# A change to a kernel

A Trainium2 kernel in Tile. Each change is traced through the code before it is run; then its result is given, and at the end why.

## The inputs

From the reference program:

~~~python
D_MODEL = 1024
BATCH = 1
SEQ = 256
DEPTH = 1
CHUNK = 64
N_META = 16
Q_BLOCK = 128
SB_HEADS = 8
SB_HEAD_DIM = 64
SB_WIDTH = SB_HEADS * SB_HEAD_DIM
MLA_HEADS = 8
MLA_Q_LORA = 384
MLA_KV_LORA = 256
MLA_NOPE = 64
MLA_ROPE = 32
MLA_V = 64
MLA_WIDTH = MLA_HEADS * MLA_V
ROPE_THETA = 10000.0
N_BRANCH = 2
IN_COLS = 3 * SB_WIDTH + MLA_Q_LORA + MLA_KV_LORA + MLA_ROPE + N_BRANCH * D_MODEL
D_FF = 2816
EPS = 1e-6
NEG_INF = -1e30
PAD_CHUNK_ID = 2 ** 30
N_HEADS = 8
HEAD_DIM = 64
ATTN_WIDTH = N_HEADS * HEAD_DIM
CONV_WIDTH = D_MODEL // 2
CONV_KERNEL = 31
N_EXPERTS = 32
TOP_K = 4
D_EXPERT = D_MODEL
SWIGLU_LIMIT = 7.0
SWIGLU_ALPHA = 1.702
MOE_BLOCK = 128
RMS_EPS = 1e-5
LN_EPS = 1e-5
N_MOD = 6
COL_SIZES = (CONV_WIDTH, CONV_WIDTH,
             ATTN_WIDTH, ATTN_WIDTH, ATTN_WIDTH,
             N_HEADS,
             D_MODEL, D_MODEL)
IN_COLS_2 = sum(COL_SIZES)
_drawn_inputs = setup_inputs
def setup_inputs(seed=0):
    out = dict(first_inputs(seed))
    for name, value in second_inputs(seed + 1).items():
        if name != "x":
            out[name + "_2"] = value
    return out
def setup_inputs(seed=0):
    import zlib
    import numpy as np
    out = dict(_drawn_inputs(seed))
    spreads = {}
    factors = {'ffn1_pre_g': 3.162,
     'ffn1_post_g': 4.167,
     'mix_pre_g': 2.759,
     'b_gate': 7.509,
     'q_norm_g': 8.0,
     'kv_norm_g': 8.0,
     'mix_post_g': 3.677,
     'ffn2_pre_g': 5.335,
     'ffn2_post_g': 7.506,
     'b_ada_2': 3.853,
     'norm1_g_2': 8.0,
     'conv_b_2': 55.12,
     'conv_ln_g_2': 38.978,
     'conv_ln_b_2': 64.0,
     'norm2_g_2': 3.195,
     'b_router_2': 29.313,
     'b_exp_in_2': 23.69,
     'b_exp_out_2': 64.0}
    for name, (base, spread) in spreads.items():
        noise = np.random.default_rng([zlib.crc32(name.encode()), seed]).standard_normal(out[name].shape)
        drawn = base * np.exp(spread * noise) if base else spread * noise
        out[name] = __import__('jax').numpy.asarray(drawn.astype(out[name].dtype))
    for name, factor in factors.items():
        out[name] = (out[name] * factor).astype(out[name].dtype)
    return out
~~~

## The kernel

This version passes the check below. Parts that the changes do not touch are left out, as marked.

~~~python
from contextlib import ExitStack
from itertools import chain, cycle
import numpy as np
import concourse.bass as bass
import concourse.tile as tile
from concourse import mybir
from concourse._compat import with_exitstack
F32 = mybir.dt.float32
F32R = mybir.dt.float32r
U32 = mybir.dt.uint32
I32 = mybir.dt.int32
AF = mybir.ActivationFunctionType
ALU = mybir.AluOpType
AX = mybir.AxisListType
P = 128
NM = 16
TR = 256
T = TR + NM
D = 1024
DC = D // P
DFF = 2816
FC = DFF // P
NE = 32
FIX = 3
SL = 64
NEG = -1e30
SIG, EXP = "sigmoid_and_others", "natural_log_exp_and_others"
WT = 2048
RAW = 5
# ... lines 30 to 37 stand in the diff
    ("ffn1_pre_g", 1024), ("ffn1_post_g", 1024), ("mix_pre_g", 1024), ("b_gate", 2048),
    ("q_norm_g", 384), ("kv_norm_g", 256), ("mix_post_g", 1024), ("ffn2_pre_g", 1024),
    ("ffn2_post_g", 1024), ("c_2", 1024), ("b_ada_2", 6144), ("norm1_g_2", 1024),
    ("conv_w_2", 31 * 512), ("conv_b_2", 512), ("conv_ln_g_2", 512), ("conv_ln_b_2", 512),
# ... lines 42 to 49 left out
_CONST = [("ident", P), ("tri", P), ("utri", P), ("cmask", P), ("iota", P), ("iota2", P), ("half", 2)]
_CCOL = {}
_n = 0
for _name, _size in _CONST:
    _CCOL[_name] = _n
    _n += _size
NCONST = _n
def _constants():
    c = np.zeros((P, NCONST), np.float32)
    i = np.arange(P)
    def put(name, v):
        c[:, _CCOL[name]: _CCOL[name] + v.shape[1]] = v
    put("ident", np.eye(P))
    put("tri", (i[:, None] >= i[None, :]).astype(np.float32))
    put("utri", (i[:, None] < i[None, :]).astype(np.float32))
    put("cmask", np.where(i[None, :] <= i[:, None], 0.0, NEG))
    put("iota", np.tile((i % SL)[None, :], (P, 1)))
    put("half", (i[:, None] // NM == np.array([1, 0])[None, :]).astype(np.float32))
    put("iota2", np.tile(i[None, :], (P, 1)))
    return c
def _rope_tables():
    pos = np.concatenate([np.arange(NM, T), np.arange(NM)]).astype(np.float32)
    inv = (np.float32(10000.0) ** (-np.arange(16, dtype=np.float32) / np.float32(16))).astype(np.float32)
    ang = (pos[None, :] * inv[:, None]).astype(np.float32)
    cos, sin = np.cos(ang), np.sin(ang)
    return np.concatenate([np.tile(cos, (8, 1)), np.tile(np.concatenate([-sin, sin]), (4, 1))], axis=1).astype(np.float32)
def _tiles(f):
# ... lines 77 to 79 left out
    def ffn(n):
        wg, wu, wd = (f[f"{n}_w_{x}"][0] for x in ("gate", "up", "down"))
        for g in range(FC // 2):
            yield cut(wg, 0, 8, 256 * g, 256 * g + 256)
            yield cut(wu, 0, 8, 256 * g, 256 * g + 256)
            if g >= ADA0:
                yield next(ada)
        for g in range(4):
            for k0, k1 in ((0, 8), (8, 16), (16, 22)):
                yield cut(wd, k0, k1, 256 * g, 256 * g + 256)
                if k0 == 0 and g <= ADA0 or k0 == 8 and g < ADA0 - 3:
                    yield next(ada)
# ... lines 92 to 95 left out
    gates = [cut(w, 0, 8, 2208 + 256 * g, 2208 + 256 * g + 256) for g in range(8)]
    yield from gates[:4]
# ... lines 98 to 108 left out
    yield from gates[4:]
# ... lines 110 to 118 left out
    pad = np.zeros((D, P - 8), np.float32)
# ... lines 120 to 131 left out
_DENSE = {
    "ffn1_w_gate": (D, DFF), "ffn1_w_up": (D, DFF), "ffn1_w_down": (DFF, D), "w_in": (D, 4256),
    "w_uq": (384, 8, 96), "w_ukv": (256, 8, 128), "w_sb_o": (512, D), "w_mla_o": (512, D), "w_out": (D, D),
    "ffn2_w_gate": (D, DFF), "ffn2_w_up": (D, DFF), "ffn2_w_down": (DFF, D), "w_ada_2": (D, 6144),
    "w_in_2": (D, 4616), "w_conv_out_2": (512, D), "w_attn_out_2": (512, D), "w_out_2": (D, D),
    "w_router_2": (D, NE),
}
_SHAPES = [t.shape[1:] for t in _tiles({n: np.broadcast_to(np.float32(0), (1,) + s) for n, s in _DENSE.items()})]
class K:
    def __init__(self, ctx, tc, a):
        nc = self.nc = tc.nc
        self.tc, self.a, self.ctx = tc, a, ctx
        self.cp = ctx.enter_context(tc.tile_pool(name="const", bufs=1, reuse_waits="tile"))
        self.wp = ctx.enter_context(tc.tile_pool(name="w", bufs=1, reuse_waits="tile"))
        self.pp = ctx.enter_context(tc.tile_pool(name="ps", bufs=1, space=bass.MemoryType.PSUM))
        cp = self.cp
        self.n_tile = 0
        self.places = cycle([self.raw])
# ... lines 150 to 155 left out
        self.con = cp.tile([P, NCONST], F32, name="con")
# ... lines 157 to 162 left out
        self.ahead.append(self.next_raw())
        load_x(5, 8)
        nc.sync.dma_start(out=self.par[:, DC:], in_=a["par"][:, DC:])
        nc.sync.dma_start(out=self.con, in_=a["con"])
# ... lines 167 to 173 left out
        self.eps5 = filled("eps5", 1e-5)
        self.mod = cp.tile([P, 48], F32, name="mod")
        self.gm = cp.tile([P, 2, DC], F32, name="gm")
        self.ident = self.const("ident")
# ... lines 178 to 184 left out
    def const(self, name):
        n = dict(_CONST)[name]
        return self.con[:, _CCOL[name]:_CCOL[name] + n]
    def psum(self):
        return self.pp.tile([P, 512], F32, tag="ps", name="ps", bufs=3)
    def psum2(self):
        return self.pp.tile([P, 512], F32, tag="at", name="at", bufs=5)
    def special(self, name, **kw):
# ... lines 193 to 195 left out
        if self.tables != name:
            t = self.nc.scalar.preload_act_table_set(name).ins
# ... lines 198 to 200 left out
        i = self.nc.scalar.activation(**kw).ins
        self.tc.add_manual_dep(i, self.preload, dep, reason="tables")
        self.specials.append(i.name)
    in_order = False
    def load(self, src, kc, n, parts=1, t=None):
        if t is None:
            t = next(self.places)()
        v = t[:, :kc * n].rearrange("p (k n) -> p k n", k=kc)
        q = -(-kc // parts)
        for i in range(0, kc, q):
            with self.tc.issue_after(self.last_load) if self.in_order else ExitStack():
                self.last_load = self.nc.sync.dma_start(out=v[:, i:i + q], in_=src[:, i:i + q]).ins
# ... lines 213 to 220 left out
    def split(self, v, pool=None):
# ... lines 222 to 225 left out
        for c in (slice(0, q), slice(q, kc)):
# ... lines 227 to 234 left out
            parts.append((wh, wl))
        return lambda k, s: tuple(w[:, k % q, s] for w in parts[k // q])
    def weight(self):
        w = self.split(self.ahead.pop(0) if self.ahead else self.next_raw())
        for _ in range(self.per_tile):
# ... lines 240 to 244 left out
    def chain(self, ps, lhs, rhs, kc, first=True, last=True):
# ... lines 246 to 262 left out
    def rstd_of(self, pool, r, ps, n, width, eps):
        if r is None:
            r = pool.tile([P, T], F32, tag="rstd", name="rstd", bufs=1)
        self.special(EXP, out=r[:, :n], in_=ps[:, :n], func=AF.Ln, scale=1.0 / width, bias=eps)
        self.special(EXP, out=r[:, :n], in_=r[:, :n], func=AF.Exp, scale=-0.5)
        return r[:, :n]
    def squares(self, pool, chunk, nch, n, tag="sq"):
        ps = self.psum2()
        for c in range(nch):
            sq = pool.tile([P, T], F32, tag=tag, name="sq", bufs=4)
# ... lines 273 to 301 left out
    def evacuate(self, pool, ps, out, gain, c, nch, sums, half=1.0):
        self.nc.vector.tensor_scalar(out=out, in0=ps, scalar1=gain, scalar2=half, op0=ALU.mult, op1=ALU.mult)
        self.square(pool, ps, c, nch, sums)
    def square(self, pool, x, c, nch, sums, by_token=False):
        nc = self.nc
        acc, total = sums
# ... lines 308 to 312 left out
        sq = pool.tile([P, T], F32, tag="sq1", name="sq1", bufs=2)[:, :n]
# ... lines 314 to 326 left out
    def opening(self, products, r, n, m, eps, gain, xh, xl, uh, ul, prev=None, shift=None):
        nc, xT = self.nc, self.xT
        with self.tc.tile_pool(name="open", bufs=1, reuse_waits="tile") as pool:
            if prev is not None:
                n0, total = prev
                rp = self.rstd_of(pool, pool.tile([P, T], F32, name="rp"), total, n0, D, self.eps6)
            sums = self.psum2()
            for c in range(DC):
# ... lines 335 to 342 left out
                sq = pool.tile([P, T], F32, tag="sq", name="sq", bufs=3)[:, :n]
# ... lines 344 to 385 left out
        ps = k.psum()
        nc.tensor.matmul(ps, lhsT=k.ones_r, rhs=ah, start=True, stop=False)
        nc.tensor.matmul(ps, lhsT=k.ones_r, rhs=al, start=False, stop=True)
# ... lines 389 to 393 left out
def ffn(k, name, n, ada, prev=None):
    nc, tc = k.nc, k.tc
    with tc.tile_pool(name=name, bufs=1, reuse_waits="tile") as fp:
# ... lines 397 to 403 left out
        for g in range(FC // 2):
# ... lines 405 to 410 left out
            for b in range(2):
                sg = fp.tile([P, T], F32, tag="sg", name="sg", bufs=3)[:, :n]
                if g == 0:
                    pg, pu = (ps[b][:, :n] for ps in (pgs, pus))
                    x = fp.tile([P, T], F32, tag="sg", name="xg", bufs=3)[:, :n]
# ... lines 416 to 430 left out
        for g in range(4):
            pss = [k.psum() for _ in range(2)]
# ... lines 433 to 442 left out
def stick_breaking(k, mp, qz, kT, vn, yh, yl):
    nc, psum = k.nc, k.psum2
    tri, ones = k.const("tri"), k.ones
# ... lines 446 to 479 left out
        at = {}
# ... lines 481 to 486 left out
        py = psum()
# ... lines 488 to 496 left out
        ps = k.psum()
        k.chain(ps[:m, :ncol], lambda j: (uh[:, j, o:o + m], ul[:, j, o:o + m]), lambda j: w(j, slice(0, ncol)), nk)
        nc.scalar.activation(out=vn[:m, b, col:col + ncol], in_=ps[:m, :ncol], func=AF.Copy)
def mixer1(k, prev):
    nc, tc, psum, xT = k.nc, k.tc, k.psum, k.xT
    with ExitStack() as es:
        mp = es.enter_context(tc.tile_pool(name="m1", bufs=1, reuse_waits="tile"))
# ... lines 504 to 512 left out
        def gates(i):
# ... lines 514 to 521 left out
        with ExitStack() as sb:
# ... lines 523 to 528 left out
            pss = [p() for p in (k.psum, k.psum2) for _ in range(2)]
# ... lines 530 to 584 left out
def latent(k, mp, lp, uh, ul, mh, ml):
# ... lines 586 to 605 left out
        ps = psum()
# ... lines 607 to 658 left out
    with tc.tile_pool(name="mla1", bufs=1, reuse_waits="tile") as tp:
# ... lines 660 to 662 left out
        for c in range(4):
# ... lines 664 to 684 left out
            for i, (r, o, a, b) in enumerate(((P, 0, 0, 256), (P, 128, 256, 384), (2 * NM, 0, 384, 640))):
                for j, pT in enumerate(pTs):
                    v = slice((2 * c + j) * 64, (2 * c + j) * 64 + 64)
                    t = nc.tensor.matmul(py[64 * j:64 * j + 64, o:256], lhsT=v2[:r, i, v], rhs=pT[:r, a:b], start=(i == 0), stop=(i == 2)).ins
# ... lines 689 to 691 left out
def softmax(k, ps, p, st, blocks, scale, row=None):
# ... lines 693 to 698 left out
    for tb, (o, w) in enumerate(blocks):
        k.special(EXP, out=p[:, o:o + w], in_=ps[:, o:o + w], func=AF.Exp, scale=scale,
                             bias=st[:, tb:tb + 1], accum_out=st[:, 2 + tb:3 + tb])
    nc.vector.reciprocal(out=st[:, 2:4], in_=st[:, 2:4])
    for tb, (o, w) in enumerate(blocks):
# ... lines 704 to 708 left out
def modulation(k):
    nc, mod = k.nc, k.mod
    b0 = _PCOL["b_ada_2"]
    nc.vector.tensor_tensor(out=mod, in0=mod, in1=k.par[:, b0:b0 + 48], op=ALU.add)
    for i, (n, s) in enumerate((("norm1_g_2", 8), ("norm2_g_2", 32))):
        g0 = _PCOL[n]
        nc.vector.scalar_tensor_tensor(out=k.gm[:, i], in0=mod[:, s:s + 8], scalar=1.0, in1=k.par[:, g0:g0 + 8],
                                       op0=ALU.add, op1=ALU.mult)
def mixer2(k, prev):
    nc, tc, psum, xT = k.nc, k.tc, k.psum, k.xT
    with tc.tile_pool(name="m2", bufs=1, reuse_waits="tile") as mp:
# ... lines 720 to 729 left out
        with ExitStack() as es:
# ... lines 731 to 736 left out
            ws = [k.weight() for _ in range(2)]
            pss = [p() for p in (k.psum, k.psum2) for _ in range(2)]
            with tc.tile_pool(name="x2", bufs=1, reuse_waits="tile") as xp:
                xh = xp.tile([P, DC, TR + 2], F32R, name="xh")
                xl = xp.tile([P, DC, TR + 2], F32R, name="xl")
                k.split_act(k.mod[:, 0:DC].unsqueeze(2).to_broadcast([P, DC, 2]), xh[:, :, TR:], xl[:, :, TR:])
                r = k.opening([(ws[i // 2], i % 2, pss[i][:, :TR + 2]) for i in range(4)], r, TR, TR, k.eps5,
                              lambda c: k.gm[:, 0, c:c + 1], xh, xl, uh, ul, prev, shift=lambda c: k.mod[:, c:c + 1])
            for i, ps in enumerate(pss):
                nc.vector.tensor_copy(out=col[:, i:i + 1], in_=ps[:, TR:TR + 1])
                nc.vector.tensor_tensor(out=ap[:, i, 30:], in0=ps[:, :TR], in1=r, op=ALU.mult)
                nc.scalar.activation(out=ap[:, i, 30:], in_=ap[:, i, 30:], func=AF.Identity, bias=col[:, i:i + 1])
            for g in range(2):
                w = k.weight()
                for b in range(2):
                    ps = psum()
                    k.chain(ps[:, :TR], k.cols(w, b), rhs, DC)
                    s = mp.tile([P, T], F32, tag="sg", name="sgate", bufs=2)
# ... lines 755 to 765 left out
            with tc.tile_pool(name="fox", bufs=1, reuse_waits="tile") as fp:
# ... lines 767 to 769 left out
            for g in range(8):
                w = k.weight()
                if g % 2 and len(k.first) < EARLY:
                    k.first.append(expert_tile(k, 0, len(k.first), k.early[len(k.first)]))
# ... lines 774 to 789 left out
            r = k.rstd_of(mp, None, k.squares(mp, lambda c: ac[:, c], 4, TR), TR, 512, k.eps5)
            branch(k, gt, 0, yh, yl, halves=(1,))
            for c in range(4):
                nc.vector.scalar_tensor_tensor(out=ac[:, c], in0=ac[:, c], scalar=k.pcol("conv_ln_g_2", c), in1=r,
                                               op0=ALU.mult, op1=ALU.mult)
                s = mp.tile([P, T], F32, tag="sg", name="ssig", bufs=2)
                k.special(SIG, out=s[:, :TR], in_=ac[:, c], func=AF.Sigmoid, bias=k.pcol("conv_ln_b_2", c))
# ... lines 797 to 801 left out
        lg, cb = [k.psum2() for _ in range(3)], k.cp.tile([P, NE], F32, name="cb")
        ps, sh = psum(), k.y[:, 0:4].rearrange("p c (b t) -> p (c b) t", b=2)
        nc.vector.tensor_copy(out=sh, in_=k.mod[:, 24:32].unsqueeze(2).to_broadcast([P, DC, P]))
        for c in range(DC):
            nc.tensor.matmul(ps[:, :NE], lhsT=sh[:, c], rhs=wr[:, c], start=(c == 0), stop=(c == DC - 1))
        nc.vector.tensor_tensor(out=cb, in0=ps[:, :NE], in1=k.par[:, NPAR - NE:], op=ALU.add)
        branch(k, gt, 1, ch, cl, uh, ul)
        bs.close()
        k.ahead = [k.next_raw() for _ in range(4)]
        early_tiles(k, EARLY2)
        for i in range(EARLY, EARLY + EARLY2):
            k.first.append(expert_tile(k, 0, i, k.early[i]))
        sums = mp.tile([P, T], F32, tag="acc2", name="acc2", bufs=1), lg[2]
        for g in range(4):
            w = k.weight()
            for b in range(2):
# ... lines 818 to 820 left out
                nc.vector.scalar_tensor_tensor(out=xT[:, j, :TR], in0=ps[:, :TR], scalar=k.mod[:, 16 + j:17 + j],
# ... lines 822 to 824 left out
                for i in range(max(j - 1, 0), j + (j == DC - 1)):
                    ps = k.psum2()
                    for tb in range(2):
                        x = k.y[:, i, tb * P:tb * P + P]
                        nc.tensor.matmul(lg[tb][:, :NE], lhsT=x, rhs=wr[:, i], start=(i == 0), stop=(i == DC - 1))
                        nc.tensor.transpose(ps[:, tb * P:tb * P + P], x, k.ident)
                    nc.scalar.activation(out=k.y[:, i], in_=ps[:, :TR], func=AF.Copy)
    return lg, cb
def forgetting(k, fp, uh, ul, yh, yl):
# ... lines 834 to 843 left out
    ps = psum()
# ... lines 845 to 849 left out
    k.special(EXP, out=e, in_=e, func=AF.Ln, bias=1.0)
# ... lines 851 to 856 left out
    ps = psum()
    for tb in range(2):
# ... lines 859 to 873 left out
    cmask = k.const("cmask").unsqueeze(1).to_broadcast([P, 2, P])
    for c in range(4):
        py, pTs = psum(), []
        for j in range(2):
# ... lines 878 to 881 left out
            for tb, (o, w) in enumerate(blocks):
# ... lines 883 to 885 left out
            nc.vector.tensor_tensor(out=d, in0=d, in1=cmask, op=ALU.add)
            for tb, (o, w) in enumerate(blocks):
# ... lines 888 to 892 left out
            turned = nc.scalar.activation(out=pT, in_=ps[:, 0:384], func=AF.Copy).ins
            pTs.append(pT)
        for tb in range(2):
            for j, pT in enumerate(pTs):
                v = slice((2 * c + j) * 64, (2 * c + j) * 64 + 64)
                t = nc.tensor.matmul(py[64 * j:64 * j + 64, tb * P:256], lhsT=vn[:, tb, v], rhs=pT[:, 256 * tb:256 + P * tb],
                                     start=(tb == 0), stop=(tb == 1)).ins
# ... lines 900 to 907 left out
def moe(k, out, scores):
# ... lines 909 to 911 left out
    with ExitStack() as es:
        gp = es.enter_context(tc.tile_pool(name="tok", bufs=1, reuse_waits="tile"))
        h2h = gp.tile([P, 2, D], F32R, name="h2h")
        h2l = gp.tile([P, 2, D], F32R, name="h2l")
        G = gp.tile([P, 2, NE], F32, name="G")
        pos = gp.tile([P, 2, NE], F32, name="pos")
# ... lines 918 to 923 stand in the diff
            w = n * sl
            hot = mp.tile([P, 2, GW * SL], F32R, tag="hot", name="hot", bufs=1)
            io = k.const("iota")[:, :SL] if sl == SL else k.const("iota2")
            for tb in range(2):
                t = nc.vector.tensor_tensor(out=hot[:, tb, :w].rearrange("p (n s) -> p n s", n=n),
                                            in0=io.unsqueeze(1).to_broadcast([P, n, sl]),
# ... lines 930 to 955 stand in the diff
            gs = mp.tile([P, 1], F32, tag="gs", name="gs", bufs=1)
            nc.vector.tensor_copy(out=gs, in_=ps[:, 511:512])
# ... lines 958 to 969 stand in the diff
                    for m in range(2):
                        o = pss[0][m * SL:m * SL + SL] if half else pss[m]
                        mm(o, lhsT=x(2 * q + j), rhs=w[:, 2 * j + m], start=(q == 0 and j == 0), stop=(q == 3 and j == 1))
            def banks():
                return [psum() for _ in range(1 if half else 2)]
# ... lines 975 to 981 stand in the diff
                for ps in pss:
                    t = mp.tile([P, 512], F32, tag="hs", name="hs", bufs=2)
                    nc.scalar.activation(out=t, in_=ps, func=AF.Copy)
                    hs.append(t)
                for t in hs:
                    ps = psum2()
# ... lines 988 to 1013 stand in the diff
            turn(1, pss)
            if last:
                gs = yield "third"
                C = yield
                for q in range(4):
                    yield last(q, chunk, gs, C)
                return
            pss = banks()
            for q in range(4):
                product(pss, chunk, w(8 + q), q)
            gs = yield "third"
            if half:
                ys = [mp.tile([P, 512], F32R, tag=f"y{m}", name=f"y{m}", bufs=1) for m in range(2)]
                for m, t in enumerate(ys):
                    h, l = (slice(SL * i, SL * i + SL) for i in (m, 1 - m))
                    nc.scalar.activation(out=t[h], in_=pss[0][h], func=AF.Copy, scale=gs[h])
                    nc.vector.scalar_tensor_tensor(out=t[l], in0=pss[0][h], scalar=gs[h], in1=t[h].bitcast(F32),
                                                   op0=ALU.mult, op1=ALU.subtract)
            else:
                ys = [mp.tile([P, 512], F32, tag=f"y{m}", name=f"yf{m}", bufs=1) for m in range(2)]
                for t, ps in zip(ys, pss):
                    nc.scalar.activation(out=t, in_=ps, func=AF.Copy, scale=gs)
            yield lambda c: [(ys[c // 4][:, c % 4 * P:c % 4 * P + P], not half)]
        def terms(c, yc):
            return [(l, C.bitcast(F32) if exact else C) for ys, C in yc for l, exact in ys(c)]
        def add(ps, c):
            for i in range(2):
                x = xT[:, c + i, :TR]
                nc.vector.scalar_tensor_tensor(out=x, in0=ps[:, 256 * i:256 * i + 256], scalar=k.mod[:, 40 + c + i:41 + c + i],
                                               in1=x, op0=ALU.mult, op1=ALU.add)
        def combine(yc):
            for c in range(0, DC, 2):
                ps = psum2()
                for i in range(2):
                    ts = terms(c + i, yc)
                    for j, (l, r) in enumerate(ts):
                        mm(ps[:, 256 * i:256 * i + 256], lhsT=l, rhs=r, start=(j == 0), stop=(j == len(ts) - 1))
                add(ps, c)
        def last_columns(q, u, gs, C, total):
            w = k.load(k.a["last"][q].rearrange("p (k n) -> p k n", k=16), 16, P)
            pss = [psum()]
            pss.append(pss[0] if q < 3 else psum())
            with tc.issue_after(k.outs[q - 2]) if q > 1 else ExitStack():
                for c in range(DC):
                    for m, ps in enumerate(pss):
                        mm(ps[SL * m:SL * m + SL, :P], lhsT=u(c), rhs=w[:, 2 * c + m], start=(c == 0), stop=(c == DC - 1))
            out = psum2()
            z = mp.tile([P, 512], F32R, tag=f"y{q % 2}", name="z", bufs=1)
            for m, ps in enumerate(pss):
                t = z[:, m * P:m * P + P]
                h, l = (slice(SL * i, SL * i + SL) for i in (m, 1 - m))
                nc.scalar.activation(out=t[h], in_=ps[h, :P], func=AF.Copy, scale=gs[h])
                nc.vector.scalar_tensor_tensor(out=t[l], in0=ps[h, :P], scalar=gs[h], in1=t[h].bitcast(F32),
                                               op0=ALU.mult, op1=ALU.subtract)
# ... lines 1068 to 1074 stand in the diff
                    nc.scalar.activation(out=y[:, c], in_=xT[:, c, :TR], func=AF.Copy, scale=k.pcol("final_g_2", c))
        def finish(total=None):
            if total is None:
                total = psum()
                sqs = []
                for c in range(0, DC, 2):
                    sq = mp.tile([P, 2, TR], F32, tag="hs", name="sq", bufs=2)
                    t = nc.scalar.activation(out=sq, in_=xT[:, c:c + 2, :TR], func=AF.Square)
                    sqs.append(sq)
                    if c and c < DC - 2:
                        nc.vector.tensor_tensor(out=sqs[0], in0=sqs[0], in1=sq, op=ALU.add)
                for x in (sqs[0], sq):
                    nc.vector.tensor_tensor(out=x[:, 0], in0=x[:, 0], in1=x[:, 1], op=ALU.add)
                    mm(total[:, :TR], lhsT=k.ones, rhs=x[:, 0], start=(x is not sq), stop=(x is sq))
# ... lines 1089 to 1095 stand in the diff
                    nc.vector.tensor_tensor(out=d, in0=d, in1=r.unsqueeze(1).to_broadcast([P, 2, TR]), op=ALU.mult)
                else:
                    for i in range(c, c + 2):
                        nc.vector.scalar_tensor_tensor(out=y[:, i], in0=xT[:, i, :TR], scalar=k.pcol("final_g_2", i), in1=r,
# ... lines 1100 to 1105 left out
        visits = [(SL, b1[:, 16 * e:16 * e + 16], e, lambda tb, e=e: pos[:, tb, e:e + 1], lambda tb, e=e: G[:, tb, e:e + 1])
                  for e in range(FIX)]
        def start(v, x):
            sl, bias, e, col, gcol = visits[v]
            if v == NE - 1:
                total, k.outs = psum2(), {}
                return expert(x, sl, bias, fixed(v), lambda *a: last_columns(*a, total) or total)
            if isinstance(e, int):
                w = fixed(e)
            else:
                with tc.issue_after(k.last_load):
                    w = at(nc.values_load(e, engines=(mybir.EngineType.SP,), min_val=0, max_val=NE - 1))
            return expert(x, sl, bias, w)
        more = [mp.tile([P, WT], F32, name=f"more{i}") for i in range(MORE)]
        early, more = ([lambda t=t: t for t in x] for x in (k.early, more))
        ring = [k.raw] * RAW + more
        k.places = chain(ring, early, ring, cycle(early + [k.f_place] + ring))
# ... lines 1123 to 1150 stand in the diff
                if v == 0:
                    o = order(k, mp, G, pos, cnt, b1)
                    for i in range(NE - FIX - 1):
                        visits.append((SL, o.b1r[:, i], o.idI[0:1, i:i + 1], lambda tb, i=i: o.posr[:, tb, i:i + 1],
                                       lambda tb, i=i: o.gr[:, tb, i:i + 1]))
                    visits.insert(FULL, (P, o.b1m, o.mI[0:1, 0:1], lambda tb: o.posm[:, tb:tb + 1], lambda tb: o.gm[:, tb:tb + 1]))
                if v + 1 < NE and v + 1 not in xs:
                    fill(v + 1)
                next(gen)
                sl, _, _, col, gcol = visits[v]
# ... lines 1161 to 1166 stand in the diff
                    for total in gen:
# ... lines 1168 to 1174 stand in the diff
        k.tables, k.in_order = "loop", False
        n_more = nc.values_load(nI[0:1, 0:1], min_val=0, max_val=15)
        with tc.For_i(0, n_more, 1) as j:
            e = nc.values_load(eI[0:1, bass.ds(j, 1)], min_val=0, max_val=NE - 1)
            pj = mp.tile([P, 2, 1], F32, tag="pj", name="pj", bufs=1)
            gj = mp.tile([P, 2, 1], F32, tag="gj", name="gj", bufs=1)
            bj = mp.tile([P, 16], F32, tag="bj", name="bj", bufs=1)
# ... lines 1182 to 1188 stand in the diff
                next(gen)
            combine([(gen.send(gs), C)])
            finish()
class Order:
    pass
def order(k, mp, G, pos, cnt, b1):
    v = k.nc.vector
    o = Order()
    n = NE - FIX - 1
    iota = k.const("iota")
# ... lines 1199 to 1201 left out
    k.nc.vector.max(out=m8, in_=cnt[:, FIX:NE - 1])
    k.nc.vector.max_index(out=i8, in_max=m8, in_values=cnt[:, FIX:NE - 1])
    v.tensor_copy(out=m, in_=i8[:, 0:1])
    v.tensor_scalar(out=m, in0=m, scalar1=float(FIX), scalar2=None, op0=ALU.add)
# ... lines 1206 to 1210 left out
    ids = iota[:, FIX:FIX + n]
    v.tensor_scalar(out=hi, in0=ids, scalar1=m, scalar2=None, op0=ALU.is_ge)
    v.tensor_scalar(out=lo, in0=ids, scalar1=m, scalar2=None, op0=ALU.is_lt)
# ... lines 1214 to 1221 stand in the diff
        one = mp.tile([P, 2], F32, name=name + "m")
        row = lambda q: q.unsqueeze(1).to_broadcast([P, 2, q.shape[1]])
        v.tensor_tensor(out=t0[:, :, :n], in0=x[:, :, FIX:FIX + n], in1=row(lo), op=ALU.mult)
        v.tensor_tensor(out=t1[:, :, :n], in0=x[:, :, FIX + 1:FIX + 1 + n], in1=row(hi), op=ALU.mult)
        v.tensor_tensor(out=r, in0=t0[:, :, :n], in1=t1[:, :, :n], op=ALU.add)
        v.tensor_tensor(out=t0, in0=x, in1=row(o.hot), op=ALU.mult)
        k.nc.vector.tensor_reduce(out=one, in_=t0, axis=AX.X, op=ALU.add)
        res += [r, one]
    o.posr, o.posm, o.gr, o.gm = res
# ... lines 1231 to 1233 left out
    t = mp.tile([P, 512], F32, tag="hs", name="b1t", bufs=2)
    col = lambda q: q.unsqueeze(2).to_broadcast([P, q.shape[1], 16])
    tr = t[:, :16 * n].rearrange("p (e f) -> p e f", f=16)
    v.tensor_tensor(out=o.b1r, in0=b[:, FIX:FIX + n], in1=col(lo), op=ALU.mult)
    v.tensor_tensor(out=tr, in0=b[:, FIX + 1:FIX + 1 + n], in1=col(hi), op=ALU.mult)
    v.tensor_tensor(out=o.b1r, in0=o.b1r, in1=tr, op=ALU.add)
    tm = t.rearrange("p (e f) -> p e f", f=16)
# ... lines 1241 to 1252 stand in the diff
    m8 = rp.tile([P, 2, 8], F32, name="m8")
    i8 = rp.tile([P, 2, 8], U32, name="i8")
    idx = rp.tile([P, 2, 4], F32, name="idx")
    g4 = rp.tile([P, 2, 4], F32, name="g4")
    st = rp.tile([P, 4], F32, name="gst")
    for tb in range(2):
# ... lines 1259 to 1266 stand in the diff
    chosen = nc.vector.tensor_reduce(out=M, in_=byj, axis=AX.X, op=ALU.add).ins
    ps = psum()
    mm(ps[:, 0:2 * NE], lhsT=k.const("utri"), rhs=M.rearrange("p b e -> p (b e)"), start=True, stop=False)
    mm(ps[:, NE:2 * NE], lhsT=ones, rhs=M[:, 0], start=False, stop=True)
    nc.vector.scalar_tensor_tensor(out=pos, in0=ps[:, :2 * NE].rearrange("p (b e) -> p b e", b=2), scalar=1.0, in1=M,
                                   op0=ALU.add, op1=ALU.mult)
    nc.vector.tensor_scalar(out=pos, in0=pos, scalar1=-1.0, scalar2=None, op0=ALU.add)
    def h2(tb, after=chosen):
        by = lambda x: x.rearrange("p (c d) -> p c d", c=DC)
        x = k.y[:, :, tb * P:tb * P + P]
        nc.scalar.activation(out=by(h2h[:, tb]), in_=x, func=AF.Copy, scale=rt[:, tb:tb + 1])
        with k.tc.issue_after(after):
            nc.vector.scalar_tensor_tensor(out=by(h2l[:, tb]), in0=x, scalar=rt[:, tb:tb + 1], in1=by(h2h[:, tb].bitcast(F32)),
                                           op0=ALU.mult, op1=ALU.subtract)
    def gates():
        nc.vector.tensor_scalar(out=st[:, 0:2], in0=m8[:, :, 0], scalar1=-1.0, scalar2=None, op0=ALU.mult)
        for tb in range(2):
            k.special(EXP, out=g4[:, tb], in_=m8[:, tb, 0:4], func=AF.Exp, bias=st[:, tb:tb + 1],
# ... lines 1285 to 1287 left out
        nc.vector.tensor_tensor(out=oh, in0=oh, in1=flat(g4), op=ALU.mult)
        nc.vector.tensor_reduce(out=G, in_=byj, axis=AX.X, op=ALU.add)
        ps = psum()
        mm(ps[:, 0:NE], lhsT=ones, rhs=M[:, 0], start=True, stop=False)
        mm(ps[:, 0:NE], lhsT=ones, rhs=M[:, 1], start=False, stop=True)
        nc.vector.tensor_copy(out=cnt, in_=ps[:, :NE])
        ps = psum()
        for tb in range(2):
            nc.tensor.transpose(ps[:NE, tb * P:tb * P + P], G[:, tb], ident)
        nc.vector.tensor_copy(out=GT, in_=ps[:NE, :TR])
    return h2, gates
def overflow(k, mp, G, pos, cnt, o):
    nc = k.nc
    iota = k.const("iota")
# ... lines 1302 to 1304 left out
    ind = mp.tile([P, 512], F32, tag="hs", name="ind", bufs=2).rearrange("p (j e) -> p j e", j=16)
    tmp = mp.tile([P, 512], F32, tag="hs", name="tmp", bufs=2).rearrange("p (j e) -> p j e", j=16)
# ... lines 1307 to 1313 left out
    v.tensor_scalar(out=nb, in0=cnt, scalar1=SL + 0.5, scalar2=None, op0=ALU.is_gt)
    v.tensor_tensor(out=t32, in0=nb, in1=o.hot, op=ALU.mult)
    v.tensor_tensor(out=nb, in0=nb, in1=t32, op=ALU.subtract)
    for m in (2, 3):
        v.tensor_scalar(out=t32, in0=cnt, scalar1=m * SL + 0.5, scalar2=None, op0=ALU.is_gt)
# ... lines 1319 to 1336 left out
    v.tensor_scalar(out=kF, in0=kF, scalar1=1.0, scalar2=float(SL), op0=ALU.add, op1=ALU.mult)
    for tb in range(2):
        pick(posO[:, tb], row(pos[:, tb]))
        v.tensor_tensor(out=posO[:, tb], in0=posO[:, tb], in1=kF, op=ALU.subtract)
        pick(gO[:, tb], row(G[:, tb]))
    return eI, nI, posO, gO
@with_exitstack
def tile_blocks(ctx, tc, a, out):
# ... lines 1345 to 1350 left out
    scores = mixer2(k, prev)
    k.dense.close()
    moe(k, out, scores)
def pack(inputs):
# ... lines 1355 to 1359 left out
    par[:, :NPAR - 1 - NE] = np.concatenate([f[n].reshape(-1, P) for n, _ in _PAR], axis=0).T
# ... lines 1361 to 1363 left out
    arr["con"] = _constants()
    arr["rope"] = _rope_tables().reshape(P, 2, T)
    dense = np.zeros((len(_SHAPES), P, WT), np.float32)
    for i, t in enumerate(_tiles(f)):
# ... lines 1368 to 1373 left out
    arr["b2"] = np.ascontiguousarray(f["b_exp_out_2"][0])
    return arr
def kernel(**inputs):
# ... lines 1377 to 1387 left out
    return np.ascontiguousarray(y.transpose(2, 1, 0)).reshape(1, TR, D)
~~~

## The check

Each version is built for the chip and then run in the instruction-level simulator with its race detector on. The run must end, and the outputs must be finite and agree with the reference within bounds. A version can fail by a data race, a semaphore race, a deadlock, NaN or inf, wrong values, a read of memory that it has not written, or a refusal by the build. The simulator fills memory that was never written with NaN and refuses most reads of bytes that still belong to an earlier tile. Tile gives a tile its slot at its first write; tiles of one tag take their slots in the order in which the code first writes them, while other ready work may be reordered; a deadlock over slots is found when the kernel is built.

## Change 1, to the kernel above

~~~diff
--- before.py
+++ after.py
@@ -30,8 +30,8 @@
 EARLY, EARLY2 = 4, 4
 FULL = 19
 GW = 4
-XB = 2
-MORE = 2
+XB = 5
+MORE = 4
 ADA0 = 5
 AB = 4
 _PAR = [
@@ -918,6 +918,9 @@
         b2, GT = k.f_place()[:NE, :D], k.f_place()[:NE, D:D + TR]
         cnt = gp.tile([P, NE], F32, name="cnt")
         mp = es.enter_context(tc.tile_pool(name="moe", bufs=1, reuse_waits="tile"))
+        places = cycle([mp.tile([P, DC * SL], F32, name=f"x{i}") for i in range(XB)])
+        C = mp.tile([P, TR], F32R, name="C")
+        sg = mp.tile([P, 4, SL], F32, name="sg")
         y = k.y
         b1 = k.par[:, _PCOL["b_exp_in_2"]:_PCOL["b_exp_in_2"] + 16 * NE]
         def gather(src, n, sl=SL, then=None):
@@ -930,26 +933,37 @@
                                             in1=src(tb).unsqueeze(2).to_broadcast([P, n, sl]), op=ALU.is_equal).ins
             if then:
                 then(t)
-            x = mp.tile([P, DC, GW * SL], F32, tag="xg", name="xg", bufs=XB)[:, :, :w]
-            m = 2 if 2 * w <= 512 else 1
+            xs = [next(places) for _ in range(w // SL)]
+            if sl == SL:
+                xs = [x.rearrange("p (c s) -> p c s", c=DC) for x in xs]
+                chunks = [lambda c, x=x: x[:, c] for x in xs]
+            else:
+                xs = [x.rearrange("p (c s) -> p c s", c=DC // 2) for x in xs]
+                chunks = [lambda c: xs[c // (DC // 2)][:, c % (DC // 2)]]
+            def out(js, c, ps):
+                for i in range(m):
+                    for j in js:
+                        nc.scalar.activation(out=chunks[j](c + i), in_=ps[:, i * w + j * sl:i * w + j * sl + sl],
+                                             func=AF.Identity, bias=k.mod[:, 24 + c + i:25 + c + i])
+            m, pss = 2 if 2 * w <= 512 else 1, []
             for c in range(0, DC, m):
                 ps = psum2()
                 for i in range(m):
                     s = slice((c + i) * P, (c + i) * P + P)
                     for j, (h, tb) in enumerate(((h2h, 0), (h2h, 1), (h2l, 0), (h2l, 1))):
                         mm(ps[:, i * w:i * w + w], lhsT=h[:, tb, s], rhs=hot[:, tb, :w], start=(j == 0), stop=(j == 3))
-                for i in range(m):
-                    nc.scalar.activation(out=x[:, c + i], in_=ps[:, i * w:i * w + w], func=AF.Identity,
-                                         bias=k.mod[:, 24 + c + i:25 + c + i])
-            return x
+                out(range(1 if then else n), c, ps)
+                pss.append((c, ps))
+            for c, ps in pss if then else ():
+                out(range(1, n), c, ps)
+            return chunks
         def scatter(col, gcol, sl):
-            hg = mp.tile([P, 2, P], F32, tag="hg", name="hg", bufs=1)
+            hg = k.con[:, _CCOL["tri"]:_CCOL["tri"] + 2 * P].rearrange("p (b s) -> p b s", b=2)
             ps = psum2()
             for tb in range(2):
                 nc.vector.tensor_scalar(out=hg[:, tb], in0=k.const("iota" if sl == SL else "iota2"), scalar1=col(tb),
                                         scalar2=None, op0=ALU.is_equal)
                 nc.tensor.transpose(ps[:, tb * P:tb * P + P], hg[:, tb], ident)
-            C = mp.tile([P, TR], F32R, tag="C", name="C", bufs=1)
             nc.scalar.activation(out=C, in_=ps[:, :TR], func=AF.Copy)
             for tb in range(2):
                 mm(ps[:, 511:512], lhsT=hg[:, tb], rhs=gcol(tb), start=(tb == 0), stop=(tb == 1))
@@ -958,12 +972,6 @@
             return C, gs
         def expert(x, sl, b1, w, last=None):
             half = sl == SL
-            u = [mp.tile([P, DC * SL], F32, tag="u", name="u", bufs=2) for _ in range(1 if half else 2)]
-            if half:
-                u = u[0].rearrange("p (c s) -> p c s", c=DC)
-                us = [u[:, 4 * p:4 * p + 4] for p in range(2)]
-            else:
-                us = [t.rearrange("p (c s) -> p c s", c=4) for t in u]
             chunk = lambda c: us[c // 4][:, c % 4]
             def product(pss, x, w, q):
                 for j in range(2):
@@ -975,7 +983,7 @@
             def first(p):
                 pss = banks()
                 for q in range(4):
-                    product(pss, lambda c: x[:, c], w(4 * p + q), q)
+                    product(pss, x, w(4 * p + q), q)
                 return pss
             def turn(p, pss):
                 hs, pt = [], []
@@ -988,26 +996,32 @@
                     for j in range(4):
                         nc.tensor.transpose(ps[:, j * P:j * P + P], t[:, j * P:j * P + P], ident)
                     pt.append(ps)
-                gu = mp.tile([P, 8, P], F32, tag="gu", name="gu", bufs=1)
+                gu = [mp.tile([P, 4, P], F32, tag=t, name="gu", bufs=b) for t, b in (("gu", 1), ("hs", 2))[:len(pt)]]
                 bias = b1.rearrange("p (m c) -> p c m", m=2)[:, 4 * p:4 * p + 4]
                 if half:
-                    v = gu[:, :4].rearrange("p j (m s) -> p j m s", m=2)
+                    v = gu[0].rearrange("p j (m s) -> p j m s", m=2)
                     nc.vector.tensor_tensor(out=v, in0=pt[0].rearrange("p (j m s) -> p j m s", j=4, m=2),
                                             in1=bias.unsqueeze(3).to_broadcast([P, 4, 2, SL]), op=ALU.add)
                     g, l = v[:, :, 0], v[:, :, 1]
                 else:
                     for m in range(2):
-                        nc.vector.tensor_tensor(out=gu[:, 4 * m:4 * m + 4], in0=pt[m].rearrange("p (j s) -> p j s", j=4),
+                        nc.vector.tensor_tensor(out=gu[m], in0=pt[m].rearrange("p (j s) -> p j s", j=4),
                                                 in1=bias[:, :, m:m + 1].to_broadcast([P, 4, P]), op=ALU.add)
-                    g, l = gu[:, :4], gu[:, 4:]
+                    g, l = gu
                 nc.vector.tensor_scalar(out=g, in0=g, scalar1=7.0, scalar2=None, op0=ALU.min)
-                s = mp.tile([P, 4, sl], F32, tag="s" if half else "hs", name="s", bufs=2)
+                s = sg if half else mp.tile([P, 4, sl], F32, tag="hs", name="s", bufs=2)
                 k.special(SIG, out=s, in_=g, func=AF.Sigmoid, scale=1.702)
                 nc.vector.tensor_scalar(out=l, in0=l, scalar1=-7.0, scalar2=7.0, op0=ALU.max, op1=ALU.min)
                 nc.vector.tensor_tensor(out=s, in0=g, in1=s, op=ALU.mult)
                 nc.vector.scalar_tensor_tensor(out=us[p], in0=l, scalar=1.0, in1=s, op0=ALU.add, op1=ALU.mult)
             pss = first(0)
             yield "first"
+            u = [mp.tile([P, DC * SL], F32, tag=t, name="u", bufs=1) for t in (("u",) if half else ("u", "y1"))]
+            if half:
+                u = u[0].rearrange("p (c s) -> p c s", c=DC)
+                us = [u[:, 4 * p:4 * p + 4] for p in range(2)]
+            else:
+                us = [t.rearrange("p (c s) -> p c s", c=4) for t in u]
             turn(0, pss)
             pss = first(1)
             yield "second"
@@ -1068,7 +1082,7 @@
                 k.outs[q] = mm(out[:, TR * m:TR * m + TR], lhsT=t, rhs=C, start=True, stop=True).ins
             add(out, 2 * q)
             for c in range(2 * q, 2 * q + 2):
-                sq = mp.tile([P, TR], F32, tag="s", name="sq", bufs=2)
+                sq = mp.tile([P, 512], F32, tag="hs", name="sq", bufs=2)[:, :TR]
                 nc.scalar.activation(out=sq, in_=xT[:, c, :TR], func=AF.Square)
                 mm(total[:, :TR], lhsT=k.ones, rhs=sq, start=(c == 0), stop=(c == DC - 1))
                 if c < DC - 2:
@@ -1089,7 +1103,7 @@
                 with tc.issue_after(t.ins):
                     for c in range(DC - 2):
                         nc.scalar.activation(out=y[:, c], in_=xT[:, c, :TR], func=AF.Copy, scale=k.pcol("final_g_2", c))
-            r = k.rstd_of(mp, None, total, TR, D, k.eps5)
+            r = k.rstd_of(mp, sg.rearrange("p c s -> p (c s)"), total, TR, D, k.eps5)
             for c in range(0, DC, 2):
                 d = y[:, c:c + 2]
                 if c < DC - 2:
@@ -1123,28 +1137,21 @@
         xs = {}
         def fill(v):
             if v == FULL:
-                xs[v] = gather(visits[v][3], 1, P)
+                xs[v], = gather(visits[v][3], 1, P)
                 return
             i = v - FIX - (v > FULL)
-            m = min(GW, (FULL if v < FULL else NE) - v)
-            x = gather(lambda tb: o.posr[:, tb, i:i + m], m)
-            for j in range(m):
-                xs[v + j] = x[:, :, j * SL:j * SL + SL]
+            m = min({FULL + 1: 3}.get(v, GW), (FULL if v < FULL else NE) - v)
+            xs.update(enumerate(gather(lambda tb: o.posr[:, tb, i:i + m], m), v))
         with tc.tile_pool(name="route", bufs=1, reuse_waits="tile", side="right") as rp:
-            h2, gates = route(k, rp, *scores, h2h, h2l, G, pos, GT, cnt)
+            h2, gates = route(k, rp, sg, *scores, h2h, h2l, G, pos, GT, cnt)
             h2(0)
-            x = gather(lambda tb: pos[:, tb, 0:FIX], FIX, then=lambda t: h2(1, t))
-            for v in range(FIX):
-                xs[v] = x[:, :, v * SL:v * SL + SL]
+            xs.update(enumerate(gather(lambda tb: pos[:, tb, 0:FIX], FIX, then=lambda t: h2(1, t))))
             gates()
         with tc.block(name="experts", schedule_with_timeline_sim=True):
             yc, pend = [(lambda c: [(b2[:, c * P:c * P + P], True)], GT)], None
             for v in range(NE):
                 gen = start(v, xs.pop(v))
                 next(gen)
-                if v == 1:
-                    with tc.issue_after(k.last_load):
-                        k.last_load = nc.sync.dma_start(out=b2, in_=k.a["b2"]).ins
                 if pend:
                     combine(pend)
                     pend = None
@@ -1161,6 +1168,9 @@
                 C, gs = scatter(col, gcol, sl)
                 next(gen)
                 k.in_order = True
+                if v == 1:
+                    with tc.issue_after(k.last_load):
+                        k.last_load = nc.sync.dma_start(out=b2, in_=k.a["b2"]).ins
                 if v == NE - 1:
                     gen.send(gs)
                     total = gen.send(C)
@@ -1168,7 +1178,7 @@
                         pass
                     finish(total)
                     break
-                pend, yc = yc + [(gen.send(gs), C)], []
+                pend = [(gen.send(gs), C)] + yc * (v == 1)
                 if v == 10:
                     more = overflow(k, mp, G, pos, cnt, o)
         eI, nI, posO, gO = more
@@ -1182,7 +1192,7 @@
             nc.vector.tensor_copy(out=pj, in_=posO[:, :, bass.ds(j, 1)])
             nc.vector.tensor_copy(out=gj, in_=gO[:, :, bass.ds(j, 1)])
             nc.vector.tensor_copy(out=bj, in_=b1[:, bass.ds(e * 16, 16)])
-            x = gather(lambda tb: pj[:, tb], 1)
+            x, = gather(lambda tb: pj[:, tb], 1)
             C, gs = scatter(lambda tb: pj[:, tb], lambda tb: gj[:, tb], SL)
             gen = expert(x, SL, bj, at(e))
             for _ in range(3):
@@ -1214,8 +1224,8 @@
     k.nc.vector.tensor_tensor(out=o.idI, in0=ids[0:1], in1=hi[0:1], op=ALU.add)
     o.hot = mp.tile([P, NE], F32, name="mhot")
     v.tensor_scalar(out=o.hot, in0=iota[:, :NE], scalar1=m, scalar2=None, op0=ALU.is_equal)
-    t0 = mp.tile([P, 2, NE], F32, name="ot0")
-    t1 = mp.tile([P, 2, NE], F32, name="ot1")
+    t = mp.tile([P, 512], F32, tag="hs", name="ot", bufs=2)
+    t0, t1 = (t[:, 64 * i:64 * i + 64].rearrange("p (b e) -> p b e", b=2) for i in range(2))
     res = []
     for name, x in (("pos", pos), ("g", G)):
         r = mp.tile([P, 2, n], F32, name=name + "r")
@@ -1241,12 +1251,13 @@
     v.tensor_tensor(out=tm, in0=b, in1=col(o.hot), op=ALU.mult)
     k.nc.vector.tensor_reduce(out=o.b1m, in_=tm.rearrange("p e f -> p f e"), axis=AX.X, op=ALU.add)
     return o
-def route(k, rp, pl, cb, h2h, h2l, G, pos, GT, cnt):
+def route(k, rp, sg, pl, cb, h2h, h2l, G, pos, GT, cnt):
     nc, psum = k.nc, k.psum
     mm = nc.tensor.matmul
     ident, iota, ones = k.ident, k.const("iota"), k.ones
     rt = k.rstd_of(rp, rp.tile([P, 2], F32, name="rt"), pl[2], 2, D, k.eps5)
-    lg = rp.tile([P, 2, NE], F32, name="lg")
+    lgM = k.const("cmask").rearrange("p (x b e) -> p x b e", x=2, b=2)
+    lg, M = lgM[:, 0], lgM[:, 1]
     for tb in range(2):
         nc.vector.scalar_tensor_tensor(out=lg[:, tb], in0=pl[tb][:, :NE], scalar=rt[:, tb:tb + 1], in1=cb,
                                        op0=ALU.mult, op1=ALU.add)
@@ -1259,8 +1270,7 @@
         nc.vector.max(out=m8[:, tb], in_=lg[:, tb])
         nc.vector.max_index(out=i8[:, tb], in_max=m8[:, tb], in_values=lg[:, tb])
     nc.vector.tensor_copy(out=idx, in_=i8[:, :, 0:4])
-    M = rp.tile([P, 2, NE], F32, name="M")
-    oh = rp.tile([P, 8, NE], F32, name="oh")
+    oh = sg.rearrange("p b (j e) -> p (b j) e", e=NE)
     flat = lambda x: x.rearrange("p b j -> p (b j)").unsqueeze(2).to_broadcast([P, 8, NE])
     byj = oh.rearrange("p (b j) e -> p b e j", b=2)
     nc.vector.tensor_tensor(out=oh, in0=iota[:, :NE].unsqueeze(1).to_broadcast([P, 8, NE]), in1=flat(idx), op=ALU.is_equal)
~~~

### Trace

1. The diff in order.
 - `XB` 2 to 5, `MORE` 2 to 4: five x slots, two more 8 KiB weight places.
 - New untagged tiles `x0..x4` (2 KiB each), `C` (1 KiB), `sg` (1 KiB).
 - `gather` writes per-visit slots and returns chunk functions; with `then`, expert 0's evacuations precede those of experts 1 and 2.
 - `scatter`: `hg` moves into the `tri` and `utri` columns of `con`; `C` is one tile.
 - `expert`: `u` is made after "first" with tag `u`, plus `y1` for the full visit; `gu` is split over `gu` and `hs`; `s` is `sg` or `hs`.
 - `sq` in `last_columns` moves to `hs`; the final rstd moves to `sg`.
 - `fill` takes three at visit 20; the `b2` load and its term move a visit later; the loop unpacks `x,`.
 - `order`: `t0`, `t1` live in an `hs` tile. `route`: `lg`, `M` in `cmask`, `oh` in `sg`.

2. Does the five-slot ring overwrite an x still to be read? `fill(v+1)` runs after visit v's first(0) but before its first(1).
 - Start: visits 0-2 hold slots 0,1,2. At v=2, fill(3) writes 3,4,0,1 while slot 2 is live.
 - v=6 (slot 1): writes 2,3,4,0. v=10 (slot 0): 1,2,3,4. v=14 (slot 4): 0,1,2,3.
 - v=18 (slot 3): the full visit takes 4 and 0. v=19: fill(20) has m=3 and writes 1,2,3, so 4 and 0 survive.
 - v=22 (slot 3): 4,0,1,2. v=26 (slot 2): 3,4,0,1. v=30 (slot 1): m=min(4,1)=1, slot 2.
 No live slot is rewritten; m=4 at visit 20 would have hit slot 4, and `{FULL + 1: 3}` prevents it. Earlier reads are in code before the write, so Tile orders the WAR.

3. Chunk shapes. Half: a 512-column slot as c=8, s=64; `x[:, c]` is [128,64]. Full: `w // SL` = 2 slots, c=4, s=128; `xs[c // 4][:, c % 4]` is [128,128]. `out` copies `ps[:, i*w + j*sl : ... + sl]`; for n=4, w=256, m=2, the last column is 512. For n=3, w=192, m=2, it ends at 384. The `x=x` default binds each slot, and `x(2 * q + j)` now receives the function directly. `xs[v], =` and `enumerate(..., v)` give keys matching the visits: i at v=31 is 27, the last of `posr`'s 28. Every chunk is written before its product.

4. Can deferred evacuation exhaust `at`? Four PSUM tiles, c=0,2,4,6, are held of `bufs=5`. The three score tiles `pl` also use this tag, but `lg` and `rt` read them in `route` before the gather writes. Those releases depend on nothing later. `h2(1)`, called from `then`, uses no PSUM. The second evacuation loop precedes `gates` and the first turn, so no slot cycle forms.

5. `hg` over `tri` and `utri`: these are columns 128 to 383, adjacent in `_CONST`, 2P wide. The printed user `lhsT=k.const("utri")` is in `route`, ahead of the first `scatter`; `tri` is read in `stick_breaking`. Both are earlier in code. The printed part of `overflow` and `order` takes only `iota` from the constants; their omitted lines cannot be checked. `ident` at 0-127 and both iotas lie outside. Each `hg[:, tb]` is written before its transpose. The overwrite is a dependency Tile sees on `con`.

6. `cmask`: 128 columns = 2 x 2 x 32, so `lg` is columns 0-63 and `M` 64-127. `forgetting` uses the mask before `moe`. `lg` is written from PSUM before `max`; `M` by the reduce before its matmuls; `M.rearrange("p b e -> p (b e)")` stays contiguous. In `gates`, `M[:, 0]` is still intact, since `hg` does not reach `cmask`.

7. `sg` as `oh`: [128,4,64] becomes (4·2)=8 by 32, mergeable because j steps 32 and b steps 64. `gates` multiplies `oh` and reduces it into G before expert 0's turn(0) writes `sg`. The final r is `sg` as 256 columns, written by Ln before Exp and before the multiplies, after the last turn. In the loop the code order is again turn, combine, finish.

8. Single `C`: is it overwritten while a pending combine needs it? In visit v, `combine(pend)` precedes `scatter`. In the last visit `last_columns` uses the newly scattered C. The closure and the assignment `C, gs = scatter(...)` name the same object.

9. Full-visit slots. turn: two `hs` tiles hold A and B; transposes read both; `gu[1]` then takes A and `s` takes B. Both are read by the final write to `us[p]`, so turn(1) can reuse them. `us[1]` takes `y1` first at turn(1); visit 18's y1 was read in the combine before turn(0). `yf1` wants `y1` after all third products have read `us[1]`. With `u` at one buffer, the former visit's third products already stand ahead. No cycle. Both `g, l` are [128,4,128], matching `s` and `us[p]`.

10. `b2` and GT. The load stands after visit 1's "second" step; `yc * (v == 1)` adds the term to visit 1's pend, combined in visit 2. Visit 0's pend has only its own term, visits 2 onward likewise, so the bias is added exactly once. Does a weight reuse `f_place` first? Assuming eight early tiles (EARLY 4 + EARLY2 4), the chain delivers 9+8+9 places and then 8 early ones: f_place is the 35th. Expert 0 needs 4 further loads, experts 1 and 2 need 12 each, 28 in all, so it falls in visit 3, after the combine in code. The larger `MORE` postpones it from the 31st. The body of `f_place` is left out.

11. `order`: `ot` takes one `hs` buffer and `b1t` the other; t0 and t1 each hold 64 columns, unpacked before `t` is rebound. Their reduce ends ahead of `b1t`'s use. The ensuing turns wait for both. `overflow`'s `ind` and `tmp` are two tiles in two buffers. `last_columns`' `sq` is read by a square-sum matmul and released.

12. Space in `moe`: x 10240-16384 = -6144; more +16384; u -2048; hg -1024; gu -2048; s/sg -1024; order -512; rstd -1088: +2496 bytes, with the route pool 1536 smaller. The total is not formable from the printed lines, so a small chance of refusal remains.

13. Operands: scalar and vector read PSUM and write SBUF, legal by the Trainium skill's PSUM page; GpSimd is not involved. All new views start at partition 0, or at the existing half offsets.

14. Forecast: nothing certain to fail was found. The riskiest new access is the x slot rewritten during the full visit, closed by m=3 for visit 20; next are the constants overwritten by `hg`, closed by `utri`'s printed reader preceding it. The remaining doubt is the unformed space total and omitted lines. A pass is the likely result.

Verdict before the run: it passes the check (chance of passing: 82 in 100).

### Result

The version passed the check. It also gave the right result on a Trainium2 chip.

## Why change 1 passed

A near version deadlocked:

~~~text
DeadlockException: Deadlock detected!
Tile xg_10278 (needed by I-10291, InstActivation from kernel.py::943) is waiting for a slot of tag 'xg' (without tag= or offset=, a tile's tag is its name) of pool 'moe' (bufs=5); all of that tag's slots are held by xg_10276, xg_10277, xg_9860, xg_9861, xg_9862.
Tile hot_11578 (needed by I-11579, InstTensorTensor from kernel.py::928) is waiting for a slot of tag 'hot' (without tag= or offset=, a tile's tag is its name) of pool 'moe' (bufs=1); all of that tag's slots are held by hot_10924.
If the tiles on a line above must be live at the same time, raise bufs= for their tag or give some of them another tag.
[cut]
~~~

From that version to this one (the hunks that bear on the fault; 8 others are left out):

~~~diff
--- before.py
+++ after.py
@@ -919,4 +919,7 @@
         cnt = gp.tile([P, NE], F32, name="cnt")
         mp = es.enter_context(tc.tile_pool(name="moe", bufs=1, reuse_waits="tile"))
+        places = cycle([mp.tile([P, DC * SL], F32, name=f"x{i}") for i in range(XB)])
+        C = mp.tile([P, TR], F32R, name="C")
+        sg = mp.tile([P, 4, SL], F32, name="sg")
         y = k.y
         b1 = k.par[:, _PCOL["b_exp_in_2"]:_PCOL["b_exp_in_2"] + 16 * NE]
@@ -931,5 +934,5 @@
             if then:
                 then(t)
-            xs = [mp.tile([P, DC * SL], F32, tag="xg", name="xg", bufs=XB) for _ in range(w // SL)]
+            xs = [next(places) for _ in range(w // SL)]
             if sl == SL:
                 xs = [x.rearrange("p (c s) -> p c s", c=DC) for x in xs]
@@ -1139,8 +1141,8 @@
                 return
             i = v - FIX - (v > FULL)
-            m = min(GW - (v == FULL + 1), (FULL if v < FULL else NE) - v)
+            m = min({FULL + 1: 3}.get(v, GW), (FULL if v < FULL else NE) - v)
             xs.update(enumerate(gather(lambda tb: o.posr[:, tb, i:i + m], m), v))
         with tc.tile_pool(name="route", bufs=1, reuse_waits="tile", side="right") as rp:
-            h2, gates = route(k, rp, mp, *scores, h2h, h2l, G, pos, GT, cnt)
+            h2, gates = route(k, rp, sg, *scores, h2h, h2l, G, pos, GT, cnt)
             h2(0)
             xs.update(enumerate(gather(lambda tb: pos[:, tb, 0:FIX], FIX, then=lambda t: h2(1, t))))
~~~

The easiest place to break is the storage for the gathered x. One fill writes up to four 2 KiB blocks while the current visit still reads its own, and there are five places.

In this version `places = cycle([... for i in range(XB)])` makes five tiles once and `xs = [next(places) for _ in range(w // SL)]` reuses them. Once an x tile has been written, no later gather asks for a slot for it; a rewrite only waits for earlier readers. The order is right because `m = min({FULL + 1: 3}.get(v, GW), ...)` keeps fills off live blocks: visit 2 in block 2, fill(3) in 3, 4, 0, 1; the full visit in 4, 0, the next fill in 1, 2, 3.

The near version made new tiles under `tag="xg"`. In the message the third block of a gather, `xg_10278`, waits while `xg_10276` and `xg_10277` of the same gather and `xg_9860` to `xg_9862` hold all five slots. Persistent tiles take that wait away.

`hot` still has `bufs=1` in the passing version, so its line is likely a consequence. The printed part of the message does not say what kept the three older tiles from being released. The two versions also differ elsewhere, and no run isolates the x change. The slot rule comes from the message and from Tile's description.

The trace in hindsight. The forecast was right. Two steps misplace the `b2` load. Step 1 says that it moves a visit later, but it stays under `if v == 1:`, and only its term moves from visit 0's `pend` to visit 1's. Step 10 puts it after the "second" step, but it follows the third `next(gen)`, which ends at "third". Step 10's conclusion that the bias is added once still holds. Step 2 carried it: recounting the ring gives the slots it lists, including 4 and 0 for the full visit and 1, 2, 3 at visit 20. It treated only overwrite order; it did not say that persistent tiles, once written, need no new slot at a later gather, which is what separates this version from the one that deadlocked. Steps 4 and 9 asked about slot cycles, on other tags. Step 12's sum of +2496 bytes recounts correctly, and step 10's 35th place follows from 9+8+9+8, on its stated assumption of eight early tiles. The result settles the open doubt of step 12 about space, and the left-out lines of steps 5 and 10 for this run.

To carry over. When a gather takes several blocks at once from a small tag, check who must release each slot before the next block's first write; if tiles made once are cycled instead, check the visit-by-visit reuse order.
